# A change to a kernel

A Trainium2 kernel in Tile. Each change is traced through the code before it is run; then its result is given, and at the end why.

## The inputs

From the reference program:

~~~python
D_MODEL = 1024
BATCH = 1
SEQ = 2048
DEPTH = 1
CHUNK = 64
N_LEFT_CHUNKS = 8
BAND = (N_LEFT_CHUNKS + 1) * CHUNK
ATT_HEADS = 8
ATT_HEAD_DIM = 64
D_ATT = ATT_HEADS * ATT_HEAD_DIM
D_CONV = D_MODEL // 2
CONV_WIDTH = 3
MAX_REL = 128
N_REL = 2 * MAX_REL + 1
EPS = 1e-6
NEG_BIG = -1e30
IN_SIZES = (D_ATT, D_ATT, D_ATT, D_ATT, D_CONV, D_CONV, D_CONV, D_CONV, D_MODEL, D_MODEL)
IN_COLS = sum(IN_SIZES)
IN_SPLITS = tuple(int(s) for s in np.cumsum(IN_SIZES)[:-1])
kernel_name = "hybrid_chunk_attn_shortconv_gated_block"
_drawn_inputs = setup_inputs
def setup_inputs(seed: int = 0) -> dict:
    key = jax.random.key(seed)
    ks = jax.random.split(key, 12)
    f32 = jnp.float32
    x = jax.random.normal(ks[0], (BATCH, SEQ, D_MODEL), f32)
    norm_g = 1.0 + 0.05 * jax.random.normal(ks[1], (DEPTH, D_MODEL), f32)
    w_in = jax.random.normal(ks[2], (DEPTH, D_MODEL, IN_COLS), f32) * D_MODEL ** -0.5
    rel_bias = 0.2 * jax.random.normal(ks[3], (DEPTH, ATT_HEADS, N_REL), f32)
    w_att_out = jax.random.normal(ks[4], (DEPTH, D_ATT, D_MODEL), f32) * D_ATT ** -0.5
    conv_w = jax.random.normal(ks[5], (DEPTH, CONV_WIDTH, D_CONV), f32) * CONV_WIDTH ** -0.5
    conv_b = 0.02 * jax.random.normal(ks[6], (DEPTH, D_CONV), f32)
    w_conv_out = jax.random.normal(ks[7], (DEPTH, D_CONV, D_MODEL), f32) * D_CONV ** -0.5
    w_out = jax.random.normal(ks[8], (DEPTH, D_MODEL, D_MODEL), f32) * D_MODEL ** -0.5
    final_norm_g = 1.0 + 0.05 * jax.random.normal(ks[9], (D_MODEL,), f32)
    return {"x": x, "norm_g": norm_g, "w_in": w_in, "rel_bias": rel_bias,
            "w_att_out": w_att_out, "conv_w": conv_w, "conv_b": conv_b,
            "w_conv_out": w_conv_out, "w_out": w_out, "final_norm_g": final_norm_g}
def setup_inputs(seed=0):
    import zlib
    import numpy as np
    out = dict(_drawn_inputs(seed))
    spreads = {}
    factors = {'rel_bias': 8.0, 'conv_b': 8.0}
    for name, (base, spread) in spreads.items():
        noise = np.random.default_rng([zlib.crc32(name.encode()), seed]).standard_normal(out[name].shape)
        drawn = base * np.exp(spread * noise) if base else spread * noise
        out[name] = __import__('jax').numpy.asarray(drawn.astype(out[name].dtype))
    for name, factor in factors.items():
        out[name] = (out[name] * factor).astype(out[name].dtype)
    return out
~~~

## The kernel

This version passes the check below.

~~~python
from contextlib import ExitStack
import concourse.bass as bass
import concourse.tile as tile
from concourse import mybir
from concourse.masks import make_identity
from concourse._compat import with_exitstack
F32 = mybir.dt.float32
F32R = mybir.dt.float32r
I32 = mybir.dt.int32
AF = mybir.ActivationFunctionType
ALU = mybir.AluOpType
PSUM = bass.MemoryType.PSUM
DRAM = bass.MemoryType.DRAM
P = 128
D_MODEL = 1024
SEQ = 2048
KT = D_MODEL // P
T = 1024
NH = SEQ // T
CH = 512
NCH = T // CH
HEADS = 8
DH = 64
HALO = 512
G = T // P
WIN = 640
MASKED = -8e30
LAG = 2
EPS = 1e-6
@with_exitstack
def block_kernel(ctx, tc, xT, wt, wy, wo, bias, ng, fg, cw, cb, outT):
    nc = tc.nc
    pool = lambda name, bufs=1, **k: ctx.enter_context(tc.tile_pool(name=name, bufs=bufs, **k))
    const = pool("const")
    hp = pool("hp", 2 * KT)
    rawp = pool("rawp", 2)
    wp = pool("wp", 2)
    tp = pool("tp", 4)
    small = pool("small", 3)
    dram = pool("dram", 1, space=DRAM)
    ps_d = pool("ps_d", 3, space=PSUM)
    ps_s = pool("ps_s", 1, space=PSUM)
    ps_t = pool("ps_t", 1, space=PSUM)
    ps_m = pool("ps_m", 1, space=PSUM)
    ident = const.tile([P, P], F32, name="ident")
    make_identity(nc, ident)
    ones = const.tile([P, 2], F32, name="ones")
    nc.vector.memset(ones, 1.0)
    ng_sb = const.tile([P, KT], F32, name="ng_sb")
    nc.sync.dma_start(ng_sb, ng)
    fg_sb = const.tile([P, KT], F32, name="fg_sb")
    nc.sync.dma_start(fg_sb, fg)
    cw_sb = const.tile([P, 4, 3], F32, name="cw_sb")
    nc.sync.dma_start(cw_sb, cw)
    cb_sb = const.tile([P, 4], F32, name="cb_sb")
    nc.sync.dma_start(cb_sb, cb)
    edge = const.tile([P, 4, 2], F32, name="edge")
    nc.vector.memset(edge, 0.0)
    k_halo = [dram.tile([P, HALO], F32, name=f"k_halo{h}") for h in range(HEADS)]
    v_d = [dram.tile([P, G, HEADS, P], F32, name=f"v{i}") for i in range(NH)]
    gate_d = [[dram.tile([P, T], F32, name=f"gate{i}_{d}") for d in range(KT)] for i in range(2)]
    mid_d = [dram.tile([P, T], F32, name=f"mid{c}") for c in range(8)]
    def rms_rows(sacc, lo, hi, rb):
        n = (hi - lo) // P
        ss = ps_m.tile([P, CH], F32, tag="m", name="ss")
        for j in range(n):
            nc.tensor.matmul(ss[:, 2 * j:2 * j + 2], lhsT=sacc[:, lo + j * P:lo + (j + 1) * P], rhs=ones, start=True, stop=True)
        v = small.tile([P, n], F32, name="rv", tag="rv")
        nc.vector.tensor_scalar(v, ss[:, 0:2 * n:2], 1.0 / D_MODEL, EPS, op0=ALU.mult, op1=ALU.add)
        y = small.tile([P, n], F32, name="ry", tag="ry")
        nc.vector.tensor_single_scalar(y.bitcast(I32), v.bitcast(I32), 1, op=ALU.logical_shift_right)
        nc.vector.tensor_scalar(y.bitcast(I32), y.bitcast(I32), -1, 0x5F3759DF, op0=ALU.mult, op1=ALU.add)
        a = small.tile([P, n], F32, name="ra", tag="ra")
        for _ in range(4):
            nc.vector.tensor_mul(a, y, y)
            nc.vector.scalar_tensor_tensor(a, a, -0.5, v, op0=ALU.mult, op1=ALU.mult)
            nc.vector.scalar_tensor_tensor(y, a, 1.5, y, op0=ALU.add, op1=ALU.mult)
        out = ps_m.tile([P, CH], F32, tag="m", name="rb")
        for j in range(n):
            nc.tensor.transpose(out=out[:, j * P:(j + 1) * P], in_=y[:, j:j + 1].to_broadcast([P, P]), identity=ident)
        nc.scalar.copy(rb[:, lo:hi], out[:, :hi - lo])
        return y
    def load_x(half):
        hi = [hp.tile([P, T], F32R, tag="h", name=f"hhi{half}_{k}") for k in range(KT)]
        lo = [hp.tile([P, T], F32R, tag="h", name=f"hlo{half}_{k}") for k in range(KT)]
        sacc = tp.tile([P, T], F32, tag="t", name="sacc")
        rb = tp.tile([P, T], F32, tag="rb", name="rb", bufs=1)
        ry = tp.tile([P, G], F32, tag="ry", name="ryh", bufs=2)
        hT = (hi, lo, rb, ry)
        for c in range(NCH):
            cs = slice(c * CH, (c + 1) * CH)
            for k in range(KT):
                xr = tp.tile([P, CH], F32, tag="x", name="xr", bufs=3)
                nc.sync.dma_start(xr, xT[half, k, :, cs])
                nc.scalar.activation(hi[k][:, cs], xr, AF.Identity, scale=ng_sb[:, k:k + 1])
                nc.vector.scalar_tensor_tensor(lo[k][:, cs], xr, ng_sb[:, k:k + 1], hi[k][:, cs].bitcast(F32), op0=ALU.mult, op1=ALU.subtract)
                if k == 0:
                    nc.scalar.activation(sacc[:, cs], xr, AF.Square)
                else:
                    nc.scalar.activation(xr, xr, AF.Square)
                    nc.vector.tensor_add(sacc[:, cs], sacc[:, cs], xr)
                yield hT
            y = rms_rows(sacc, c * CH, (c + 1) * CH, rb)
            nc.vector.tensor_copy(ry[:, c * CH // P:(c + 1) * CH // P], y)
            yield hT
    def split_w(src, own=False):
        raw = rawp.tile([P, KT, P], F32, tag="raw", name="wraw")
        nc.sync.dma_start(raw, src)
        if own:
            hi = hp.tile([P, KT, P], F32R, tag="h", name="wohi")
            lo = hp.tile([P, KT, P], F32R, tag="h", name="wolo")
        else:
            hi = wp.tile([P, KT, P], F32R, tag="whi", name="whi")
            lo = wp.tile([P, KT, P], F32R, tag="wlo", name="wlo")
        nc.scalar.copy(hi, raw)
        nc.vector.tensor_sub(lo, raw, hi.bitcast(F32))
        return hi, lo
    def dense(w, rhs, cs, k0=0, nk=KT):
        whi, wlo = w
        rhi, rlo = rhs
        bank = ps_d.tile([P, CH], F32, tag="d", name="ps_d")
        ps = bank[:, :cs.stop - cs.start]
        for k in range(nk):
            nc.tensor.matmul(ps, lhsT=whi[:, k0 + k, :], rhs=rhi[k][:, cs], start=(k == 0), stop=False)
            nc.tensor.matmul(ps, lhsT=whi[:, k0 + k, :], rhs=rlo[k][:, cs], start=False, stop=False)
            nc.tensor.matmul(ps, lhsT=wlo[:, k0 + k, :], rhs=rhi[k][:, cs], start=False, stop=(k == nk - 1))
        return ps
    def phase_m(half, hT, ab):
        heads = {}
        pairs = {}
        conv = {}
        hi_lo, rb, ry = hT[:2], hT[2], hT[3]
        pt = [[ab.tile([P, KT, 2 * P], F32R, name=f"pt{i}{s}", bufs=1, tag=f"pt{i}{s}") for s in "hl"] for i in range(2)]
        def scaled(ps, c):
            t = tp.tile([P, CH], F32, tag="x", name="sc", bufs=3)
            nc.vector.tensor_mul(t, ps, rb[:, c * CH:(c + 1) * CH])
            return t
        def values():
            for pr in range(4):
                raw = rawp.tile([P, KT, P], F32, tag="raw", name="wraw")
                nc.sync.dma_start(raw, wt[8 + pr])
                wh, wl = (t[:, :, (pr % 2) * P:(pr % 2 + 1) * P] for t in pt[pr // 2])
                nc.scalar.copy(wh, raw)
                nc.vector.tensor_sub(wl, raw, wh.bitcast(F32))
            for b in range(G):
                ts = slice(b * P, (b + 1) * P)
                ps = ps_d.tile([P, CH], F32, tag="d", name="ps_v")
                for i in range(2):
                    for k in range(KT):
                        h, l = hT[0][k][:, ts], hT[1][k][:, ts]
                        for n, (x, w) in enumerate(((h, pt[i][0]), (h, pt[i][1]), (l, pt[i][0]))):
                            nc.tensor.matmul(ps[:, 2 * P * i:2 * P * (i + 1)], lhsT=x, rhs=w[:, k, :], start=(k == 0 and n == 0), stop=(k == KT - 1 and n == 2))
                st = tp.tile([P, HEADS, P], F32R, tag="t", name="vst")
                src = ps.rearrange("p (h d) -> p h d", d=DH)
                nc.scalar.activation(st[:, :, 0:DH], src, AF.Identity, scale=ry[:, b:b + 1])
                nc.vector.scalar_tensor_tensor(st[:, :, DH:P], src, ry[:, b:b + 1], st[:, :, 0:DH].bitcast(F32), op0=ALU.mult, op1=ALU.subtract)
                nc.sync.dma_start(v_d[half][:, b, :, :], st.bitcast(F32))
            for i in range(2):
                for t in pt[i]:
                    nc.gpsimd.memset(t[:, 0:6, :].bitcast(F32), 0.0)
        def ev_qk(h):
            q1 = ab.tile([P, T], F32R, tag="q1", name="q1", bufs=2)
            q2 = ab.tile([P, T], F32R, tag="q2", name="q2", bufs=2)
            kk = ab.tile([P, HALO + T], F32R, tag="kk", name="kk", bufs=2)
            bs = ab.tile([P, WIN], F32, tag="bs", name="bs", bufs=2)
            vv = ab.tile([P, (HALO + T) // P, P], F32R, tag="vv", name="vv", bufs=2)
            heads[h] = (q1, q2, kk, bs, vv)
            nc.sync.dma_start(bs, bias[h])
            nc.vector.tensor_scalar_mul(bs, bs, 8.0)
            nc.vector.memset(bs[0:64, 576:640], MASKED)
            nc.vector.memset(bs[64:128, 0:64], MASKED)
            if half:
                nc.sync.dma_start(kk[:, :HALO].bitcast(F32), k_halo[h])
            def ev(ps, c):
                cs = slice(c * CH, (c + 1) * CH)
                ks = slice(HALO + c * CH, HALO + (c + 1) * CH)
                ps = scaled(ps, c)
                nc.scalar.copy(q1[0:64, cs], ps[0:64])
                nc.vector.tensor_sub(q1[64:128, cs], ps[0:64], q1[0:64, cs].bitcast(F32))
                nc.scalar.copy(q2[64:128, cs], ps[0:64])
                nc.vector.tensor_sub(q2[0:64, cs], ps[0:64], q1[0:64, cs].bitcast(F32))
                nc.scalar.copy(kk[64:128, ks], ps[64:128])
                nc.vector.tensor_sub(kk[0:64, ks], ps[64:128], kk[64:128, ks].bitcast(F32))
                if c == NCH - 1 and half < NH - 1:
                    nc.sync.dma_start(k_halo[h], kk[:, T:T + HALO].bitcast(F32))
            return ev
        def load_v(h):
            vv = heads[h][4]
            nb = HALO // P
            if half:
                nc.sync.dma_start(vv[:, :nb, :].bitcast(F32), v_d[half - 1][:, G - nb:, h, :])
            nc.sync.dma_start(vv[:, nb:, :].bitcast(F32), v_d[half][:, :, h, :])
        def ev_z(pr):
            zs = ab.tile([P, T], F32, tag="zs", name="zs", bufs=2)
            pairs[pr] = zs
            def ev(ps, c):
                cs = slice(c * CH, (c + 1) * CH)
                ps = scaled(ps, c)
                nc.scalar.activation(zs[:, cs], ps, AF.Tanh, scale=0.5)
                nc.vector.scalar_tensor_tensor(zs[:, cs], zs[:, cs], 1.0, ps, op0=ALU.add, op1=ALU.mult)
            return ev
        def ev_gate(i, d):
            def ev(ps, c):
                t = scaled(ps, c)
                nc.scalar.activation(t, t, AF.Tanh, scale=0.5)
                nc.sync.dma_start(gate_d[i][d][:, c * CH:(c + 1) * CH], t)
            return ev
        def ev_c(b):
            gcs = tp.tile([P, T], F32, tag="t", name="gcs")
            conv[b] = [gcs]
            def ev(ps, c):
                nc.vector.tensor_mul(gcs[:, c * CH:(c + 1) * CH], ps, rb[:, c * CH:(c + 1) * CH])
            return ev
        def ev_u(b):
            a = conv[b][0]
            v = tp.tile([P, T], F32, tag="t", name="cv")
            conv[b] += [v]
            def ev(ps, c):
                lo, hi = c * CH, (c + 1) * CH
                nc.vector.tensor_mul(a[:, lo:hi], ps, a[:, lo:hi])
                nc.vector.tensor_mul(a[:, lo:hi], a[:, lo:hi], rb[:, lo:hi])
                w = [cw_sb[:, b, i:i + 1] for i in range(3)]
                nc.vector.tensor_scalar(v[:, lo:hi], a[:, lo:hi], w[2], cb_sb[:, b:b + 1], op0=ALU.mult, op1=ALU.add)
                for s in (1, 2):
                    n = s if c == 0 else 0
                    nc.vector.scalar_tensor_tensor(v[:, lo + n:hi], a[:, lo + n - s:hi - s], w[2 - s], v[:, lo + n:hi], op0=ALU.mult, op1=ALU.add)
                    if n:
                        nc.vector.scalar_tensor_tensor(v[:, :n], edge[:, b, 2 - s:2 - s + n], w[2 - s], v[:, :n], op0=ALU.mult, op1=ALU.add)
                if c == NCH - 1:
                    nc.vector.tensor_copy(edge[:, b, :], a[:, T - 2:T])
            return ev
        def ev_b(b):
            def ev(ps, c):
                cs = slice(c * CH, (c + 1) * CH)
                v = conv[b][1]
                nc.vector.tensor_mul(v[:, cs], ps, v[:, cs])
                nc.vector.tensor_mul(v[:, cs], v[:, cs], rb[:, cs])
            return ev
        def ev_zc(b):
            def ev(ps, c):
                cs = slice(c * CH, (c + 1) * CH)
                v = conv[b][1]
                ps = scaled(ps, c)
                z = tp.tile([P, CH], F32, tag="x", name="zct", bufs=3)
                nc.scalar.activation(z, ps, AF.Tanh, scale=0.5)
                nc.vector.scalar_tensor_tensor(z, z, 1.0, ps, op0=ALU.add, op1=ALU.mult)
                nc.vector.tensor_mul(v[:, cs], v[:, cs], z)
                nc.sync.dma_start(mid_d[4 + b][:, cs], v[:, cs])
            return ev
        def att_s(h, g):
            q1, q2, kk, bs, _ = heads[h]
            nb = 5 if half else min(5, g + 1)
            n = nb * P
            k1 = HALO + (g + 1) * P
            ps = ps_s.tile([P, 2, CH], F32, tag="s", name="ps_s")
            parts = [(0, n)] if nb < 5 else [(0, WIN // 2), (1, WIN // 2)]
            for i, m in parts:
                for j, q in enumerate((q1, q2)):
                    nc.tensor.matmul(ps[:, i, :m], lhsT=q[:, g * P:(g + 1) * P], rhs=kk[:, k1 - n + i * m:k1 - n + (i + 1) * m], start=(j == 0), stop=(j == 1))
            if nb < 5:
                view, bv = ps[:, 0, :n], bs[:, WIN - n:]
            else:
                view, bv = ps[:, :, :WIN // 2], bs.rearrange("p (i m) -> p i m", i=2)
            nmax = small.tile([P, 1], F32, tag="nmax", name="nmax")
            nc.vector.tensor_tensor_reduce(out=view, in0=view, in1=bv, scale=-0.125, scalar=3.0e38, op0=ALU.add, op1=ALU.min, accum_out=nmax)
            pr = ab.tile([P, WIN], F32, tag="pr", name="pr", bufs=2)
            rs = small.tile([P, 1], F32, tag="rs", name="rs")
            out = pr[:, :n] if nb < 5 else pr.rearrange("p (i m) -> p i m", i=2)
            nc.scalar.activation(out, view, AF.Exp, bias=nmax, scale=-1.0, accum_out=rs)
            nc.vector.reciprocal(rs, rs)
            nc.vector.tensor_scalar_mul(pr[:, :n], pr[:, :n], rs)
            return pr, nb
        def att_t(h, g, pr, nb):
            hi, lo = pt[(g // 2) % 2]
            n = nb * P
            ps = ps_t.tile([P, 2 * CH], F32, tag="t", name="ps_t")
            for j in range(nb):
                nc.tensor.transpose(out=ps[:, j * P:(j + 1) * P], in_=pr[:, j * P:(j + 1) * P], identity=ident)
            o = g % 2
            js = slice(5 - nb + o, 5 + o)
            qs = slice(o * P, (o + 1) * P)
            src = ps[:, :n].rearrange("p (j q) -> p j q", q=P)
            nc.scalar.copy(hi[:, js, qs], src)
            nc.vector.tensor_sub(lo[:, js, qs], src, hi[:, js, qs].bitcast(F32))
        def att_v(h, g):
            hi, lo = pt[(g // 2) % 2]
            vs, zs = heads[h][4], pairs[h // 2]
            o = h % 2
            rows = slice(o * DH, (o + 1) * DH)
            cs = slice((g - 1) * P, (g + 1) * P)
            ps = ps_m.tile([P, 2 * P], F32, tag="m", name="po")
            base = HALO // P + g - 5
            js = [j for j in range(6) if half or base + j >= HALO // P]
            for i, j in enumerate(js):
                for s in (hi, lo):
                    nc.tensor.matmul(ps, lhsT=vs[:, base + j, :], rhs=s[:, j, :], start=(i == 0 and s is hi), stop=(i == len(js) - 1 and s is lo))
            tmp = small.tile([P, 2 * P], F32, tag="otmp", name="otmp", bufs=2)
            nc.scalar.copy(tmp[rows], ps[DH:P])
            nc.vector.tensor_add(tmp[rows], ps[0:DH], tmp[rows])
            nc.vector.tensor_mul(zs[rows, cs], tmp[rows], zs[rows, cs])
            if o == 1 and g == G - 1:
                nc.sync.dma_start(mid_d[h // 2], zs)
        qk, zz = 0, 12
        tB, tC, tU, tZ, gA, gC = 16, 20, 24, 28, 32, 40
        fill = []
        for b in range(4):
            fill += [(gA + 2 * b, lambda b=b: ev_gate(0, 2 * b)), (gC + 2 * b, lambda b=b: ev_gate(1, 2 * b)), (tC + b, lambda b=b: ev_c(b)), (tU + b, lambda b=b: ev_u(b)),
                     (gA + 2 * b + 1, lambda b=b: ev_gate(0, 2 * b + 1)), (gC + 2 * b + 1, lambda b=b: ev_gate(1, 2 * b + 1)), (tB + b, lambda b=b: ev_b(b)), (tZ + b, lambda b=b: ev_zc(b))]
        order = []
        def take(n):
            for _ in range(n):
                if fill:
                    order.append((*fill.pop(0), None))
        def head(h):
            order.append((qk + h, lambda: ev_qk(h), None))
            if h == 0:
                order.append((None, None, None))
            if h % 2 == 0:
                order.append((zz + h // 2, lambda: ev_z(h // 2), h))
            else:
                order[-1] = (*order[-1][:2], h)
        take(2)
        head(0)
        for h in range(HEADS):
            if h + 1 < HEADS:
                head(h + 1)
            take([5, 3, 5, 3, 5, 3, 3, 3][h])
        take(99)
        state = {}
        def stage(i):
            u = i - 2
            if u >= 0 and u % G % 2 == 1:
                att_v(u // G, u % G)
            if i - 1 >= 0 and i - 1 < HEADS * G:
                att_t((i - 1) // G, (i - 1) % G, *state.pop(i - 1))
            if i < HEADS * G:
                if i % G == 0:
                    load_v(i // G)
                state[i] = att_s(i // G, i % G)
        total = HEADS * G + 2
        done = 0
        ready = []
        start_at = None
        nchunks = sum(1 for o in order if o[0] is not None) * NCH
        tiles = [o[0] for o in order if o[0] is not None]
        w = split_w(wt[tiles[0]])
        n = 0
        i = 0
        for ti, mk, marks in order:
            if ti is None:
                values()
                continue
            i += 1
            nw = split_w(wt[tiles[i]]) if i < len(tiles) else None
            ev = mk()
            for c in range(NCH):
                ps = dense(w, hi_lo, slice(c * CH, (c + 1) * CH))
                ev(ps, c)
                n += 1
                avail = sum(1 for a in ready if a + LAG <= n) * G
                if avail == HEADS * G:
                    avail = total
                if avail and start_at is None:
                    start_at = n
                if start_at is not None:
                    want = (n - start_at) * total / (nchunks - start_at - 2)
                    while done < avail and done < want:
                        stage(done)
                        done += 1
            if marks is not None:
                ready.append(n)
            w = nw
        while done < total:
            stage(done)
            done += 1
    def phase_c(half, cd):
        w = split_w(wy[0])
        mids = [None] * 8
        for n, i in enumerate((4, 5, 6, 7, 0, 1, 2, 3)):
            if n < 3:
                raw = tp.tile([P, T], F32, tag="t", name="mraw")
            else:
                raw = rawp.tile([P, T], F32, tag="raw", name="mraw")
            nc.sync.dma_start(raw, mid_d[i])
            hi = hp.tile([P, T], F32R, tag="h", name=f"mh{half}_{i}")
            lo = hp.tile([P, T], F32R, tag="h", name=f"ml{half}_{i}")
            for c in range(NCH):
                cs = slice(c * CH, (c + 1) * CH)
                nc.scalar.copy(hi[:, cs], raw[:, cs])
                nc.vector.tensor_sub(lo[:, cs], raw[:, cs], hi[:, cs].bitcast(F32))
            mids[i] = hi, lo
        his, los = [m[0] for m in mids], [m[1] for m in mids]
        out = []
        for d in range(KT):
            nw = split_w(wy[d + 1]) if d + 1 < KT else None
            mh = cd.tile([P, T], F32R, tag="mh", name="mmh", bufs=KT)
            ml = cd.tile([P, T], F32R, tag="ml", name="mml", bufs=KT)
            out.append((mh, ml))
            for c in range(NCH):
                cs = slice(c * CH, (c + 1) * CH)
                t = []
                for i in range(2):
                    g = tp.tile([P, CH], F32, tag="x", name=f"gl{i}", bufs=3)
                    nc.sync.dma_start(g, gate_d[i][d][:, cs])
                    t.append(g)
                for i in (1, 0):
                    ps = dense(w, (his[4 * i:4 * i + 4], los[4 * i:4 * i + 4]), cs, 4 * i, 4)
                    nc.vector.scalar_tensor_tensor(t[i], t[i], 1.0, ps, op0=ALU.add, op1=ALU.mult)
                nc.vector.tensor_add(t[0], t[0], t[1])
                nc.scalar.copy(mh[:, cs], t[0])
                nc.vector.tensor_sub(ml[:, cs], t[0], mh[:, cs].bitcast(F32))
            w = nw
        return [m[0] for m in out], [m[1] for m in out]
    def phase_d(half, cd, m, other):
        last = half == NH - 1
        sacc = tp.tile([P, T], F32, tag="t", name="sacc2")
        rb = tp.tile([P, T], F32, tag="t", name="rb2")
        ys = [cd.tile([P, T], F32, tag="y", name="y", bufs=KT - 2) for _ in range(KT - 2)]
        ys += [tp.tile([P, T], F32, tag="t", name="yt") for _ in range(2)]
        def tile_of(e, w, lo, hi):
            cs = slice(lo, hi)
            xr = tp.tile([P, CH], F32, tag="x", name="xr3", bufs=3)[:, :hi - lo]
            nc.sync.dma_start(xr, xT[half, e, :, cs])
            ps = dense(w, m, cs)
            nc.vector.scalar_tensor_tensor(ys[e][:, cs], ps, 0.25, xr, op0=ALU.mult, op1=ALU.add)
            if e == 0:
                nc.scalar.activation(sacc[:, cs], ys[e][:, cs], AF.Square)
            else:
                sq = tp.tile([P, CH], F32, tag="x", name="sq", bufs=3)[:, :hi - lo]
                nc.scalar.activation(sq, ys[e][:, cs], AF.Square)
                nc.vector.tensor_add(sacc[:, cs], sacc[:, cs], sq)
        def finish(lo, hi):
            cs = slice(lo, hi)
            rms_rows(sacc, lo, hi, rb)
            for e in range(KT):
                nc.vector.scalar_tensor_tensor(ys[e][:, cs], ys[e][:, cs], fg_sb[:, e:e + 1], rb[:, cs], op0=ALU.mult, op1=ALU.mult)
                nc.sync.dma_start(outT[e, :, half * T + lo:half * T + hi], ys[e][:, cs])
        w = split_w(wo[0], last)
        if last:
            ws = [w]
            cuts = (0, 512, 768, 1024)
            for i in range(3):
                for e in range(KT):
                    if e + 1 < KT and i == 0:
                        ws.append(split_w(wo[e + 1], True))
                    tile_of(e, ws[e], cuts[i], cuts[i + 1])
                finish(cuts[i], cuts[i + 1])
            return
        for e in range(KT):
            nw = split_w(wo[e + 1]) if e + 1 < KT else None
            for c in range(NCH):
                tile_of(e, w, c * CH, (c + 1) * CH)
                next(other, None)
                next(other, None)
            w = nw
        for _ in other:
            pass
        for c in range(NCH):
            finish(c * CH, (c + 1) * CH)
    steps = load_x(0)
    for hT in steps:
        pass
    for half in range(NH):
        with tc.tile_pool(name=f"ab{half}", bufs=1) as ab:
            phase_m(half, hT, ab)
        with tc.tile_pool(name=f"cd{half}", bufs=1) as cd:
            m = phase_c(half, cd)
            if half + 1 < NH:
                steps = load_x(half + 1)
                hT = next(steps)
            phase_d(half, cd, m, steps)
def kernel(**inputs):
    import numpy as np
    import concourse.bacc as bacc
    from concourse.bass_utils import run_bass_kernel_spmd
    a = {k: np.ascontiguousarray(v) for k, v in inputs.items()}
    w_in = a["w_in"][0]
    att, conv, dm = 512, 512, 1024
    base = np.cumsum([0, att, att, att, att, conv, conv, conv, conv, dm])
    r = np.arange
    cols = [np.concatenate([r(h * DH, (h + 1) * DH), base[1] + r(h * DH, (h + 1) * DH)]) for h in range(HEADS)]
    for i, n in ((2, 4), (3, 4), (4, 4), (5, 4), (6, 4), (7, 4), (8, 8), (9, 8)):
        cols += [base[i] + r(j * P, (j + 1) * P) for j in range(n)]
    def tiles(w):
        k, n = w.shape
        return np.ascontiguousarray(w.reshape(k // P, P, n // P, P).transpose(2, 1, 0, 3))
    q, kk = np.arange(P)[:, None], np.arange(WIN)[None, :]
    idx = np.clip(q + HALO - kk, -128, 128) + 128
    arrays = {
        "xT": np.ascontiguousarray(a["x"][0].T.reshape(KT, P, NH, T).transpose(2, 0, 1, 3)),
        "wt": tiles(w_in[:, np.concatenate(cols)]),
        "wy": np.ascontiguousarray(np.concatenate([tiles(a["w_att_out"][0]), tiles(a["w_conv_out"][0])], axis=2)),
        "wo": tiles(a["w_out"][0]),
        "bias": np.ascontiguousarray(a["rel_bias"][0][:, idx]),
        "ng": np.ascontiguousarray(a["norm_g"][0].reshape(KT, P).T),
        "fg": np.ascontiguousarray(a["final_norm_g"].reshape(KT, P).T),
        "cw": np.ascontiguousarray(a["conv_w"][0].reshape(3, 4, P).transpose(2, 1, 0)),
        "cb": np.ascontiguousarray(a["conv_b"][0].reshape(4, P).T),
    }
    nc = bacc.Bacc("TRN2", target_bir_lowering=False, num_devices=1)
    args = {k: nc.dram_tensor(k, v.shape, F32, kind="ExternalInput").ap() for k, v in arrays.items()}
    outT = nc.dram_tensor("outT", (KT, P, SEQ), F32, kind="ExternalOutput").ap()
    with tile.TileContext(nc) as tc:
        block_kernel(tc, *args.values(), outT)
    res = run_bass_kernel_spmd(nc, [arrays], core_ids=[0])
    got = res.results[0]["outT"]
    return np.ascontiguousarray(got.reshape(D_MODEL, SEQ).T)[None]
~~~

## The check

Each version is built for the chip and then run in the instruction-level simulator with its race detector on. The run must end, and the outputs must be finite and agree with the reference within bounds. A version can fail by a data race, a semaphore race, a deadlock, NaN or inf, wrong values, a read of memory that it has not written, or a refusal by the build. The simulator fills memory that was never written with NaN and refuses most reads of bytes that still belong to an earlier tile. Tile gives a tile its slot at its first write; tiles of one tag take their slots in the order in which the code first writes them, while other ready work may be reordered; a deadlock over slots is found when the kernel is built.

## Change 1, to the kernel above

~~~diff
--- before.py
+++ after.py
@@ -5,6 +5,7 @@
 from concourse.masks import make_identity
 from concourse._compat import with_exitstack
 F32 = mybir.dt.float32
+BF16 = mybir.dt.bfloat16
 F32R = mybir.dt.float32r
 I32 = mybir.dt.int32
 AF = mybir.ActivationFunctionType
@@ -25,7 +26,12 @@
 G = T // P
 WIN = 640
 MASKED = -8e30
+FIRST = 32
 LAG = 2
+WARM = 10
+PAIR = 2
+BACK = 2
+TAIL = 4
 EPS = 1e-6
 @with_exitstack
 def block_kernel(ctx, tc, xT, wt, wy, wo, bias, ng, fg, cw, cb, outT):
@@ -47,40 +53,36 @@
     ones = const.tile([P, 2], F32, name="ones")
     nc.vector.memset(ones, 1.0)
     ng_sb = const.tile([P, KT], F32, name="ng_sb")
-    nc.sync.dma_start(ng_sb, ng)
     fg_sb = const.tile([P, KT], F32, name="fg_sb")
-    nc.sync.dma_start(fg_sb, fg)
     cw_sb = const.tile([P, 4, 3], F32, name="cw_sb")
-    nc.sync.dma_start(cw_sb, cw)
     cb_sb = const.tile([P, 4], F32, name="cb_sb")
-    nc.sync.dma_start(cb_sb, cb)
     edge = const.tile([P, 4, 2], F32, name="edge")
     nc.vector.memset(edge, 0.0)
     k_halo = [dram.tile([P, HALO], F32, name=f"k_halo{h}") for h in range(HEADS)]
     v_d = [dram.tile([P, G, HEADS, P], F32, name=f"v{i}") for i in range(NH)]
     gate_d = [[dram.tile([P, T], F32, name=f"gate{i}_{d}") for d in range(KT)] for i in range(2)]
     mid_d = [dram.tile([P, T], F32, name=f"mid{c}") for c in range(8)]
-    def rms_rows(sacc, lo, hi, rb):
-        n = (hi - lo) // P
+    def rms_rows(sums, n):
+        n //= P
         ss = ps_m.tile([P, CH], F32, tag="m", name="ss")
         for j in range(n):
-            nc.tensor.matmul(ss[:, 2 * j:2 * j + 2], lhsT=sacc[:, lo + j * P:lo + (j + 1) * P], rhs=ones, start=True, stop=True)
+            for i, s in enumerate(sums):
+                nc.tensor.matmul(ss[:, 2 * j:2 * j + 2], lhsT=s[:, j * P:(j + 1) * P], rhs=ones, start=(i == 0), stop=(i == len(sums) - 1))
         v = small.tile([P, n], F32, name="rv", tag="rv")
         nc.vector.tensor_scalar(v, ss[:, 0:2 * n:2], 1.0 / D_MODEL, EPS, op0=ALU.mult, op1=ALU.add)
         y = small.tile([P, n], F32, name="ry", tag="ry")
         nc.vector.tensor_single_scalar(y.bitcast(I32), v.bitcast(I32), 1, op=ALU.logical_shift_right)
         nc.vector.tensor_scalar(y.bitcast(I32), y.bitcast(I32), -1, 0x5F3759DF, op0=ALU.mult, op1=ALU.add)
         a = small.tile([P, n], F32, name="ra", tag="ra")
-        for _ in range(4):
+        for _ in range(3):
             nc.vector.tensor_mul(a, y, y)
             nc.vector.scalar_tensor_tensor(a, a, -0.5, v, op0=ALU.mult, op1=ALU.mult)
             nc.vector.scalar_tensor_tensor(y, a, 1.5, y, op0=ALU.add, op1=ALU.mult)
         out = ps_m.tile([P, CH], F32, tag="m", name="rb")
         for j in range(n):
             nc.tensor.transpose(out=out[:, j * P:(j + 1) * P], in_=y[:, j:j + 1].to_broadcast([P, P]), identity=ident)
-        nc.scalar.copy(rb[:, lo:hi], out[:, :hi - lo])
-        return y
-    def load_x(half):
+        return y, out[:, :n * P]
+    def load_x(half, first=None, wsteps=None):
         hi = [hp.tile([P, T], F32R, tag="h", name=f"hhi{half}_{k}") for k in range(KT)]
         lo = [hp.tile([P, T], F32R, tag="h", name=f"hlo{half}_{k}") for k in range(KT)]
         sacc = tp.tile([P, T], F32, tag="t", name="sacc")
@@ -89,19 +91,37 @@
         hT = (hi, lo, rb, ry)
         for c in range(NCH):
             cs = slice(c * CH, (c + 1) * CH)
-            for k in range(KT):
-                xr = tp.tile([P, CH], F32, tag="x", name="xr", bufs=3)
-                nc.sync.dma_start(xr, xT[half, k, :, cs])
-                nc.scalar.activation(hi[k][:, cs], xr, AF.Identity, scale=ng_sb[:, k:k + 1])
-                nc.vector.scalar_tensor_tensor(lo[k][:, cs], xr, ng_sb[:, k:k + 1], hi[k][:, cs].bitcast(F32), op0=ALU.mult, op1=ALU.subtract)
+            held = []
+            if first is not None and c:
+                for sb, src in ((cw_sb, cw), (cb_sb, cb), (fg_sb, fg)):
+                    nc.sync.dma_start(sb, src)
+            def square(k, xr):
                 if k == 0:
                     nc.scalar.activation(sacc[:, cs], xr, AF.Square)
                 else:
                     nc.scalar.activation(xr, xr, AF.Square)
                     nc.vector.tensor_add(sacc[:, cs], sacc[:, cs], xr)
+            for k in range(KT):
+                if first is not None:
+                    xr = first.tile([P, CH], F32, tag="x0", name="x0", bufs=KT * NCH)
+                else:
+                    xr = tp.tile([P, CH], F32, tag="x", name="xr", bufs=3)
+                nc.sync.dma_start(xr, xT[half, k, :, cs])
+                if first is not None and c == 0 and k % 2 == 0:
+                    next(wsteps)
+                nc.scalar.activation(hi[k][:, cs], xr, AF.Identity, scale=ng_sb[:, k:k + 1])
+                nc.vector.scalar_tensor_tensor(lo[k][:, cs], xr, ng_sb[:, k:k + 1], hi[k][:, cs].bitcast(F32), op0=ALU.mult, op1=ALU.subtract)
+                held.append((k, xr))
+                if first is None:
+                    square(*held.pop())
                 yield hT
-            y = rms_rows(sacc, c * CH, (c + 1) * CH, rb)
+            for k, xr in held:
+                square(k, xr)
+            for _ in range(2):
+                yield hT
+            y, row = rms_rows([sacc[:, cs]], CH)
             nc.vector.tensor_copy(ry[:, c * CH // P:(c + 1) * CH // P], y)
+            nc.scalar.copy(rb[:, cs], row)
             yield hT
     def split_w(src, own=False):
         raw = rawp.tile([P, KT, P], F32, tag="raw", name="wraw")
@@ -115,6 +135,16 @@
         nc.scalar.copy(hi, raw)
         nc.vector.tensor_sub(lo, raw, hi.bitcast(F32))
         return hi, lo
+    def split_w_steps(src, w):
+        raw = rawp.tile([P, KT, P], F32, tag="raw", name="wraw")
+        for k in range(0, KT, 2):
+            ks = slice(k, k + 2)
+            nc.sync.dma_start(raw[:, ks, :], src[:, ks, :])
+            if k == 0:
+                nc.sync.dma_start(ng_sb, ng)
+            nc.scalar.copy(w[0][:, ks, :], raw[:, ks, :])
+            nc.vector.tensor_sub(w[1][:, ks, :], raw[:, ks, :], w[0][:, ks, :].bitcast(F32))
+            yield
     def dense(w, rhs, cs, k0=0, nk=KT):
         whi, wlo = w
         rhi, rlo = rhs
@@ -125,7 +155,7 @@
             nc.tensor.matmul(ps, lhsT=whi[:, k0 + k, :], rhs=rlo[k][:, cs], start=False, stop=False)
             nc.tensor.matmul(ps, lhsT=wlo[:, k0 + k, :], rhs=rhi[k][:, cs], start=False, stop=(k == nk - 1))
         return ps
-    def phase_m(half, hT, ab):
+    def phase_m(half, hT, ab, w):
         heads = {}
         pairs = {}
         conv = {}
@@ -245,7 +275,8 @@
                 nc.scalar.activation(z, ps, AF.Tanh, scale=0.5)
                 nc.vector.scalar_tensor_tensor(z, z, 1.0, ps, op0=ALU.add, op1=ALU.mult)
                 nc.vector.tensor_mul(v[:, cs], v[:, cs], z)
-                nc.sync.dma_start(mid_d[4 + b][:, cs], v[:, cs])
+                if b < 2:
+                    nc.sync.dma_start(mid_d[4 + b][:, cs], v[:, cs])
             return ev
         def att_s(h, g):
             q1, q2, kk, bs, _ = heads[h]
@@ -298,14 +329,16 @@
             nc.scalar.copy(tmp[rows], ps[DH:P])
             nc.vector.tensor_add(tmp[rows], ps[0:DH], tmp[rows])
             nc.vector.tensor_mul(zs[rows, cs], tmp[rows], zs[rows, cs])
-            if o == 1 and g == G - 1:
+            if o == 1 and g == G - 1 and h // 2 < 2:
                 nc.sync.dma_start(mid_d[h // 2], zs)
         qk, zz = 0, 12
         tB, tC, tU, tZ, gA, gC = 16, 20, 24, 28, 32, 40
         fill = []
         for b in range(4):
-            fill += [(gA + 2 * b, lambda b=b: ev_gate(0, 2 * b)), (gC + 2 * b, lambda b=b: ev_gate(1, 2 * b)), (tC + b, lambda b=b: ev_c(b)), (tU + b, lambda b=b: ev_u(b)),
-                     (gA + 2 * b + 1, lambda b=b: ev_gate(0, 2 * b + 1)), (gC + 2 * b + 1, lambda b=b: ev_gate(1, 2 * b + 1)), (tB + b, lambda b=b: ev_b(b)), (tZ + b, lambda b=b: ev_zc(b))]
+            gates = [(gA + 2 * b, lambda b=b: ev_gate(0, 2 * b)), (gC + 2 * b, lambda b=b: ev_gate(1, 2 * b)),
+                     (gA + 2 * b + 1, lambda b=b: ev_gate(0, 2 * b + 1)), (gC + 2 * b + 1, lambda b=b: ev_gate(1, 2 * b + 1))]
+            cv = [(tC + b, lambda b=b: ev_c(b)), (tU + b, lambda b=b: ev_u(b)), (tB + b, lambda b=b: ev_b(b)), (tZ + b, lambda b=b: ev_zc(b))]
+            fill += gates[:2] + cv[:2] + gates[2:] + cv[2:] if b < 3 else cv + gates
         order = []
         def take(n):
             for _ in range(n):
@@ -328,7 +361,7 @@
         take(99)
         state = {}
         def stage(i):
-            u = i - 2
+            u = i - BACK
             if u >= 0 and u % G % 2 == 1:
                 att_v(u // G, u % G)
             if i - 1 >= 0 and i - 1 < HEADS * G:
@@ -337,58 +370,64 @@
                 if i % G == 0:
                     load_v(i // G)
                 state[i] = att_s(i // G, i % G)
-        total = HEADS * G + 2
+        total = HEADS * G + BACK
         done = 0
         ready = []
         start_at = None
         nchunks = sum(1 for o in order if o[0] is not None) * NCH
         tiles = [o[0] for o in order if o[0] is not None]
-        w = split_w(wt[tiles[0]])
         n = 0
         i = 0
-        for ti, mk, marks in order:
-            if ti is None:
+        while order:
+            if order[0][0] is None:
+                order.pop(0)
                 values()
                 continue
-            i += 1
-            nw = split_w(wt[tiles[i]]) if i < len(tiles) else None
-            ev = mk()
+            group = [order.pop(0) for _ in range(PAIR if i == 0 else 1)]
+            ws = [w] + [split_w(wt[tiles[i + j]]) for j in range(1, len(group))]
+            i += len(group)
+            w = split_w(wt[tiles[i]]) if i < len(tiles) else None
+            evs = [mk() for _, mk, _ in group]
             for c in range(NCH):
-                ps = dense(w, hi_lo, slice(c * CH, (c + 1) * CH))
-                ev(ps, c)
-                n += 1
-                avail = sum(1 for a in ready if a + LAG <= n) * G
-                if avail == HEADS * G:
-                    avail = total
-                if avail and start_at is None:
-                    start_at = n
-                if start_at is not None:
-                    want = (n - start_at) * total / (nchunks - start_at - 2)
-                    while done < avail and done < want:
-                        stage(done)
-                        done += 1
-            if marks is not None:
+                for gw, ev in zip(ws, evs):
+                    ev(dense(gw, hi_lo, slice(c * CH, (c + 1) * CH)), c)
+                    n += 1
+                    avail = sum(1 for a in ready if a + LAG <= n) * G
+                    if avail == HEADS * G:
+                        avail = total
+                    if avail and start_at is None:
+                        start_at = n
+                    if start_at is not None:
+                        want = (n - start_at) * total / (nchunks - start_at - TAIL)
+                        while done < avail and done < want:
+                            stage(done)
+                            done += 1
+            if group[-1][2] is not None:
                 ready.append(n)
-            w = nw
         while done < total:
             stage(done)
             done += 1
-    def phase_c(half, cd):
         w = split_w(wy[0])
         mids = [None] * 8
-        for n, i in enumerate((4, 5, 6, 7, 0, 1, 2, 3)):
-            if n < 3:
-                raw = tp.tile([P, T], F32, tag="t", name="mraw")
+        for i in (7, 6, 4, 5, 0, 1, 2, 3):
+            if i in (6, 7):
+                raw = conv[i - 4][1]
+            elif i in (2, 3):
+                raw = pairs[i]
             else:
                 raw = rawp.tile([P, T], F32, tag="raw", name="mraw")
-            nc.sync.dma_start(raw, mid_d[i])
+                nc.sync.dma_start(raw, mid_d[i])
             hi = hp.tile([P, T], F32R, tag="h", name=f"mh{half}_{i}")
             lo = hp.tile([P, T], F32R, tag="h", name=f"ml{half}_{i}")
-            for c in range(NCH):
-                cs = slice(c * CH, (c + 1) * CH)
+            mids[i] = hi, lo, raw
+        for c in range(NCH):
+            cs = slice(c * CH, (c + 1) * CH)
+            for i in (7, 6, 4, 5, 0, 1, 2, 3):
+                hi, lo, raw = mids[i]
                 nc.scalar.copy(hi[:, cs], raw[:, cs])
                 nc.vector.tensor_sub(lo[:, cs], raw[:, cs], hi[:, cs].bitcast(F32))
-            mids[i] = hi, lo
+        return mids, w
+    def phase_c(half, cd, mids, w):
         his, los = [m[0] for m in mids], [m[1] for m in mids]
         out = []
         for d in range(KT):
@@ -414,61 +453,77 @@
     def phase_d(half, cd, m, other):
         last = half == NH - 1
         sacc = tp.tile([P, T], F32, tag="t", name="sacc2")
-        rb = tp.tile([P, T], F32, tag="t", name="rb2")
-        ys = [cd.tile([P, T], F32, tag="y", name="y", bufs=KT - 2) for _ in range(KT - 2)]
-        ys += [tp.tile([P, T], F32, tag="t", name="yt") for _ in range(2)]
+        ys = [cd.tile([P, T], F32, tag="y", name="y", bufs=KT - 3) for _ in range(KT - 3)]
+        ys += [tp.tile([P, T], F32, tag="t", name="yt") for _ in range(3)]
+        def load_y(e):
+            if e < KT:
+                nc.sync.dma_start(ys[e], xT[half, e])
         def tile_of(e, w, lo, hi):
             cs = slice(lo, hi)
-            xr = tp.tile([P, CH], F32, tag="x", name="xr3", bufs=3)[:, :hi - lo]
-            nc.sync.dma_start(xr, xT[half, e, :, cs])
             ps = dense(w, m, cs)
-            nc.vector.scalar_tensor_tensor(ys[e][:, cs], ps, 0.25, xr, op0=ALU.mult, op1=ALU.add)
+            nc.vector.scalar_tensor_tensor(ys[e][:, cs], ps, 0.25, ys[e][:, cs], op0=ALU.mult, op1=ALU.add)
             if e == 0:
                 nc.scalar.activation(sacc[:, cs], ys[e][:, cs], AF.Square)
-            else:
-                sq = tp.tile([P, CH], F32, tag="x", name="sq", bufs=3)[:, :hi - lo]
-                nc.scalar.activation(sq, ys[e][:, cs], AF.Square)
+                return None
+            sq = tp.tile([P, CH], F32, tag="x", name="sq", bufs=3)[:, :hi - lo]
+            nc.scalar.activation(sq, ys[e][:, cs], AF.Square)
+            if e < KT - 1:
                 nc.vector.tensor_add(sacc[:, cs], sacc[:, cs], sq)
-        def finish(lo, hi):
+            return sq
+        def finish(lo, hi, sq):
             cs = slice(lo, hi)
-            rms_rows(sacc, lo, hi, rb)
+            _, row = rms_rows([sacc[:, cs], sq], hi - lo)
             for e in range(KT):
-                nc.vector.scalar_tensor_tensor(ys[e][:, cs], ys[e][:, cs], fg_sb[:, e:e + 1], rb[:, cs], op0=ALU.mult, op1=ALU.mult)
-                nc.sync.dma_start(outT[e, :, half * T + lo:half * T + hi], ys[e][:, cs])
+                nc.vector.scalar_tensor_tensor(ys[e][:, cs], ys[e][:, cs], fg_sb[:, e:e + 1], row, op0=ALU.mult, op1=ALU.mult)
+                eng = nc.gpsimd if hi == SEQ // NH and last and e % 2 == 0 else nc.sync
+                eng.dma_start(outT[e, :, half * T + lo:half * T + hi], ys[e][:, cs])
+        load_y(0)
         w = split_w(wo[0], last)
         if last:
             ws = [w]
             cuts = (0, 512, 768, 1024)
             for i in range(3):
                 for e in range(KT):
+                    if i == 0:
+                        load_y(e + 1)
                     if e + 1 < KT and i == 0:
                         ws.append(split_w(wo[e + 1], True))
-                    tile_of(e, ws[e], cuts[i], cuts[i + 1])
-                finish(cuts[i], cuts[i + 1])
+                    sq = tile_of(e, ws[e], cuts[i], cuts[i + 1])
+                finish(cuts[i], cuts[i + 1], sq)
             return
         for e in range(KT):
-            nw = split_w(wo[e + 1]) if e + 1 < KT else None
+            nw = split_w(wo[e + 1] if e + 1 < KT else wt[FIRST])
+            load_y(e + 1)
+            sqs = []
             for c in range(NCH):
-                tile_of(e, w, c * CH, (c + 1) * CH)
+                sqs.append(tile_of(e, w, c * CH, (c + 1) * CH))
                 next(other, None)
                 next(other, None)
             w = nw
         for _ in other:
             pass
         for c in range(NCH):
-            finish(c * CH, (c + 1) * CH)
-    steps = load_x(0)
-    for hT in steps:
-        pass
+            finish(c * CH, (c + 1) * CH, sqs[c])
+        return w
+    w = (wp.tile([P, KT, P], F32R, tag="whi", name="whi"), wp.tile([P, KT, P], F32R, tag="wlo", name="wlo"))
+    with tc.tile_pool(name="first", bufs=1) as first:
+        warm = first.tile([P, CH], BF16, name="warm")
+        nc.vector.memset(warm, 0.0)
+        idle = ps_m.tile([P, CH], F32, tag="m", name="idle")
+        for _ in range(WARM):
+            nc.tensor.matmul(idle, lhsT=warm[:, :P], rhs=warm, start=True, stop=True)
+        for hT in load_x(0, first, split_w_steps(wt[FIRST], w)):
+            pass
     for half in range(NH):
         with tc.tile_pool(name=f"ab{half}", bufs=1) as ab:
-            phase_m(half, hT, ab)
+            mids, w = phase_m(half, hT, ab, w)
         with tc.tile_pool(name=f"cd{half}", bufs=1) as cd:
-            m = phase_c(half, cd)
+            m = phase_c(half, cd, mids, w)
+            steps = None
             if half + 1 < NH:
                 steps = load_x(half + 1)
                 hT = next(steps)
-            phase_d(half, cd, m, steps)
+            w = phase_d(half, cd, m, steps)
 def kernel(**inputs):
     import numpy as np
     import concourse.bacc as bacc
~~~

### Trace

1. The diff, hunk by hunk.
- Constants: `BF16`, `FIRST = 32`, `WARM = 10`, `PAIR = 2`, `BACK = 2`, `TAIL = 4`.
- The DMAs of `ng_sb`, `fg_sb`, `cw_sb` and `cb_sb` leave the prologue.
- `rms_rows` takes a list of sums, accumulates them into `ss` (`ps_m`, tag `m`), runs 3 Newton steps and returns the PSUM row.
- `load_x` gains the pool `first` (tag `x0`, 16 slots), deferred squares, `next(wsteps)` and two more yields per chunk.
- `split_w_steps` loads `wt[32]` in four pieces through one `raw` tile and loads `ng_sb`.
- `phase_m` receives `w`.
- `ev_zc` stores `mid_d[4 + b]` only for `b < 2`; `att_v` stores `mid_d[h // 2]` only for pairs 0 and 1.
- `fill` for `b = 3` becomes `cv + gates`.
- The main loop groups the first two weight tiles (tags `whi`, `wlo`); pacing uses `TAIL`.
- The mid split moves into `phase_m`: four `raw` tiles from `rawp`, sixteen `h` tiles from `hp`, chunk loop outside the tile loop.
- `phase_d`: tag `y` with 5 slots, three `yt` tiles of tag `t`, `load_y`, the last `sq` passed to `finish`, GpSimd stores, `wt[FIRST]` prefetched.
- Top level: pool `first`, warm-up matmuls into `idle` (tag `m`).

2. Are the moved constants written before they are read? At `c = 0, k = 0`, `next(wsteps)` runs before the first `activation(... scale=ng_sb[:, k:k + 1])`, and that step issues `nc.sync.dma_start(ng_sb, ng)`. The calls at k = 0, 2, 4, 6 consume exactly the four yields of `range(0, KT, 2)`, so no call exhausts the generator and all 8 k-slices of `w` are written. `cw_sb`, `cb_sb`, `fg_sb` load at `c = 1` of half 0, ahead of `ev_u` and `finish`.

3. Is `FIRST` the right tile? `take(2)` pops `gA + 0 = 32` and `gC + 0 = 40`, so `tiles[0] = 32`. For half 1, `phase_d` ends with `w = split_w(wt[FIRST])` at e = 7 and returns it. The index agrees.

4. Pool `first` and the warm-up. Sixteen `x0` slots serve 8 × 2 tiles, so holding a chunk's eight tiles for the deferred squares needs no reuse. The pool takes 16 × 2 KiB + 1 KiB = 33 KiB and closes before `ab0` opens; `pt` alone in `ab0` is 4 × 8 KiB = 32 KiB and `ab` holds more besides. `warm` is bf16, memset before use; each matmul writes 512 fp32 columns, one bank, with `start=True`.

5. Accumulation in `rms_rows`. For j = 0: `sums[0]` with start, `sums[1]` with stop, on columns 0:2. For j = 1 the start clears the bits of the whole bank. The Trainium skill, "PSUM — Partial Sum Buffer", states that such a clear touches bits and not data, and that matmuls complete in program order. Group 0 is complete by then and its data stays readable. In `finish`, `row` is the one PSUM input of the VectorE instruction; `fg_sb` and `ys[e]` are in SBUF.

6. The paired group with two slots per weight tag. `whi` tile A is `wt[32]`, B is `wt[40]`, C is `tiles[2]`, written in code before the dense calls. C needs A's slot, released after A's matmuls at c = 1. Those need `ps_d` slots: groups (A,0), (B,0), (A,1) take the three slots, so A finishes without any evacuation. Tile may move other ready work past the waiting copy into C. The release of A does not depend on C, and no cycle forms here.

7. Tag `t` (4 slots) in `phase_m`. First writes run `gcs0, cv0, ..., gcs2, cv2, gcs3, cv3`, with `vst` tiles early. `cv0` and `cv1` are released by their stores. `cv2` and `cv3` now live until the mid split. While `gcs3` lives the count is `cv2`, `gcs3`, `cv3`: three of four. For `zs` (2 slots), pairs 0 and 1 are released by their stores and pairs 2 and 3 take the two slots. Every `mid_d` index that is read (4, 5, 0, 1) is still stored.

8. The mid split and tag `raw`. `rawp = pool("rawp", 2)`, and `mraw` uses `tag="raw"` with no other `bufs`. The first loop writes four tiles by DMA, in the order i = 4, 5, 0, 1. Each is read in both trips of `for c in range(NCH)`, so `raw4` is released only after `nc.scalar.copy(hi[:, cs], raw[:, cs])` and `tensor_sub` at c = 1. `raw4` and `raw5` fill both slots once the `wy[0]` raw is released. `raw0` needs the c = 1 readers of `raw4`; `raw1` needs those of `raw5`.

9. Can the c = 1 readers of `raw4` run while c = 0 of i = 0 stands blocked? They write `hi4[:, 512:1024]` and `lo4[:, 512:1024]`. These are second writes to tiles that took their slots at c = 0. The order rule does not put these second writes behind the first write of a later tile such as hi0. First writes of tag `h` run hi7, lo7, hi6, lo6, hi4, lo4, hi5, lo5, hi0, lo0, hi1, lo1, hi2, lo2, hi3, lo3. hi4, lo4, hi5, lo5 all precede hi0. So the chain is: c = 0 of 7, 6, 4, 5; then c = 1 of 4, which is ready work and may be reordered ahead; `raw4` is released; the DMA into `raw0` runs; hi0 is first written. The same holds for `raw5` and `raw1`. The suspicion in step 8 does not become a cycle under that rule.

10. Do those `h` tiles get slots? `hp` has 16 slots, held by the 16 tiles of `hT`. The last dense call (gate tile 47, c = 1) reads all sixteen and needs nothing from the mid split, so all are released. In `phase_c`, `split_w(wy[1])` writes the next `raw` tile and needs `raw0` released, which needs only c = 1 of i = 0. Its `whi` slot is the second one, free after tile 47.

11. Tag `t` in `phase_d`, half 0. `rb2` is gone and `yt` grows to three, so `sacc2` and three `yt` live until `finish`, plus the `sacc` of `load_x(1)`. First-write order: `sacc` (in `next(steps)`), `sacc2` (e = 0), `yt5` (`load_y(5)` at e = 4), `yt6` (e = 5), `yt7` (e = 6). `yt7` is the fifth and needs `sacc` released. `load_x` now yields 2 × (8 + 2 + 1) = 22 times; one is consumed at the start and four per e, so step 21 ends e = 4 and step 22, holding the last `rms_rows` on `sacc`, runs in e = 5. That precedes `load_y(7)`.

12. Tag `x` (3 slots) and the held `sq`. The generator allocates its last `xr` at step 19 (c = 1, k = 7), in e = 4. At e = 7, `sqs[0]` and `sqs[1]` take two slots and nothing further is allocated before `finish`. For e = 7 the add into `sacc` is skipped and `sq` enters through the second matmul, so all eight squares count once. In the last half `sq` of e = 7 is read by `finish` at once; widths 512, 256, 256 give n = 4, 2, 2.

13. Tag `m` (1 slot) in `phase_d`: the `ss` of `load_x` is released by the `tensor_scalar` that reads it, and the `rb` by `nc.scalar.copy(rb[:, cs], row)`; in `finish`, `row` is released after eight reads that need no other `m` tile. In the last half the sixteen `own` tiles of `hp` follow the mids released in `phase_c`. The GpSimd stores are plain fp32 SBUF-to-DRAM copies onto disjoint ranges of `outT`.

14. Precision. The seed, even with its integer arithmetic rounded in fp32, is within about 3.5 %. A Newton step maps e to about 1.5 e²: 1.8e-3, 4.7e-6, 3e-11. Three steps reach fp32 rounding.

15. Weighing. No certain fault was found. The riskiest place is the four `mraw` tiles over two `raw` slots with the chunk loop outside: in strict code order it would deadlock at build. It is closed by the first-write order of step 9, where `for i in (7, 6, 4, 5, 0, 1, 2, 3)` puts hi4, lo4, hi5, lo5 before hi0, so the c = 1 readers can go ahead. If it fails, a slot deadlock there is the likeliest way. The forecast is a pass.

Verdict before the run: it passes the check (chance of passing: 66 in 100).

### Result

The version passed the check.

## Why change 1 passed

A near version deadlocked:

~~~text
DeadlockException: Deadlock detected!
Tile sacc2_6056 (needed by I-6111, InstActivation from kernel.py::465) is waiting for a slot of tag 't' of pool 'tp' (bufs=4); all of that tag's slots are held by sacc_6048, yt_6062, yt_6063, yt_6064.
Tile sq_6333 (needed by I-6334, InstActivation from kernel.py::468) is waiting for a slot of tag 'x' of pool 'tp' (bufs=3); all of that tag's slots are held by sq_6195, sq_6236, sq_6277.
Tile whi_6834 (needed by I-6836, InstTensorCopy from kernel.py::135) is waiting for a slot of tag 'whi' (without tag= or offset=, a tile's tag is its name) of pool 'wp' (bufs=2); all of that tag's slots are held by whi_6668, whi_6828.
[cut]
~~~

From that version to this one:

~~~diff
--- before.py
+++ after.py
@@ -456,6 +456,7 @@
         ys = [cd.tile([P, T], F32, tag="y", name="y", bufs=KT - 3) for _ in range(KT - 3)]
         ys += [tp.tile([P, T], F32, tag="t", name="yt") for _ in range(3)]
-        for e in range(KT):
-            nc.sync.dma_start(ys[e], xT[half, e])
+        def load_y(e):
+            if e < KT:
+                nc.sync.dma_start(ys[e], xT[half, e])
         def tile_of(e, w, lo, hi):
             cs = slice(lo, hi)
@@ -477,4 +478,5 @@
                 eng = nc.gpsimd if hi == SEQ // NH and last and e % 2 == 0 else nc.sync
                 eng.dma_start(outT[e, :, half * T + lo:half * T + hi], ys[e][:, cs])
+        load_y(0)
         w = split_w(wo[0], last)
         if last:
@@ -483,4 +485,6 @@
             for i in range(3):
                 for e in range(KT):
+                    if i == 0:
+                        load_y(e + 1)
                     if e + 1 < KT and i == 0:
                         ws.append(split_w(wo[e + 1], True))
@@ -490,4 +494,5 @@
         for e in range(KT):
             nw = split_w(wo[e + 1] if e + 1 < KT else wt[FIRST])
+            load_y(e + 1)
             sqs = []
             for c in range(NCH):
~~~

Tag `t` of `tp` has four slots (`pool("tp", 4)`). In half 0, `phase_d` uses five such tiles: `sacc` of `load_x(1)`, `sacc2` and three `yt`. A slot is taken at the first write, in code order, so the order of writes decides. The rule comes from Tile's allocator and the counts from the code.

The line that keeps it right is `load_y(e + 1)` inside the `e` loop. The first writes run `sacc`, `sacc2` (e = 0), then the three `yt` at e = 4, 5, 6. The fifth tile needs the slot of `sacc`. The last read of `sacc`, yield 22 of 22, is written at e = 5.

The near version loaded all eight `ys` up front. The message shows the result: sacc_6048, yt_6062, yt_6063 and yt_6064 hold the four slots, and sacc2_6056 waits.
- The `yt` tiles last until `finish`, which needs `sacc2`.
- Each `sq` before e = 7 is freed by `tensor_add(sacc[:, cs], sacc[:, cs], sq)` into `sacc2`, so sq_6195, sq_6236 and sq_6277 fill tag `x` and sq_6333 waits.
- By the yield count sq_6333 is likely the `sq` of e = 2, c = 1. The second chunk's `xr` tiles come after it in tag `x`, so `sacc` is never released.

The `whi` wait is likely downstream of this cycle. The chip: not run.

The trace in hindsight. Step 11 decided it. Its counts hold: 22 yields, one at the start and four per e, with yield 22 at e = 5 before `load_y(7)`. It did not follow the release of `sacc` through tag `x`, the link that closes the near version's cycle.

Step 14 slips: "1.8e-3, 4.7e-6, 3e-11" from a 3.5 % seed recounts to 1.8e-3, 5.1e-6, 3.8e-11. Its conclusion stands.

Steps 6 and 9 rested on Tile moving ready work ahead. The build settles that four `mraw` tiles over two `raw` slots do not deadlock. Step 15 ranked that place as the riskiest, while the observed deadlock lies in tag `t`.

To carry over. When a change gives a tag more long-lived tiles than it has slots, or moves the DMA that first writes them, list the first writes in code order. Check that the tile to be released does not depend, through this tag or another such as `x`, on a tile still waiting for a slot.
